# A change to a kernel

A Trainium2 kernel in raw Bass. Each change is traced through the code before it is run; then its result is given, and at the end why.

## The inputs

From the reference program:

~~~python
D_MODEL = 1024
BATCH = 1
SEQ = 1024
DEPTH = 1
N_Q_HEADS = 8
N_KV_HEADS = 2
HEAD_DIM = 64
WINDOW = 128
ATTN_BLOCK = WINDOW
ROPE_THETA = 10000.0
MLSTM_HEADS = 4
MLSTM_HEAD_DIM = 128
MLSTM_CHUNK = 64
CONV_WIDTH = 4
D_FF = -(-8 * D_MODEL // (3 * 256)) * 256
NORM_EPS = 1e-6
ATTN_Q_WIDTH = N_Q_HEADS * HEAD_DIM
ATTN_KV_WIDTH = N_KV_HEADS * HEAD_DIM
MLSTM_WIDTH = MLSTM_HEADS * MLSTM_HEAD_DIM
IN_SPLIT_SIZES = (ATTN_Q_WIDTH, ATTN_KV_WIDTH, ATTN_KV_WIDTH,
                  MLSTM_WIDTH, MLSTM_WIDTH, MLSTM_WIDTH, MLSTM_WIDTH,
                  MLSTM_HEADS, MLSTM_HEADS, D_MODEL, D_MODEL)
IN_WIDTH = sum(IN_SPLIT_SIZES)
RET_HEADS = 8
DSA_HEADS = 8
RET_WIDTH = RET_HEADS * HEAD_DIM
DSA_WIDTH = DSA_HEADS * HEAD_DIM
MIX_WIDTH = RET_WIDTH + DSA_WIDTH
IDX_HEADS = 8
IDX_DIM = 64
TOPK_MAX = 256
RET_CHUNK = 128
Q_BLOCK = 128
D_FF_2 = 2816
CONV_WIDTH_2 = 3
EPS = 1e-6
_drawn_inputs = setup_inputs
def setup_inputs(seed=0):
    out = dict(first_inputs(seed))
    for name, value in second_inputs(seed + 1).items():
        if name != "x":
            out[name + "_2"] = value
    return out
def setup_inputs(seed=0):
    import zlib
    import numpy as np
    out = dict(_drawn_inputs(seed))
    spreads = {}
    factors = {'conv_b': 8.0,
     'attn_sinks': 7.722,
     'mix_norm_post_2': 4.027,
     'ffn_norm_pre_2': 3.753,
     'ffn_norm_post_2': 5.511,
     'conv_b_2': 7.57}
    for name, (base, spread) in spreads.items():
        noise = np.random.default_rng([zlib.crc32(name.encode()), seed]).standard_normal(out[name].shape)
        drawn = base * np.exp(spread * noise) if base else spread * noise
        out[name] = __import__('jax').numpy.asarray(drawn.astype(out[name].dtype))
    for name, factor in factors.items():
        out[name] = (out[name] * factor).astype(out[name].dtype)
    return out
~~~

## The kernel

This version passes the check below. Parts that the changes do not touch are left out, as marked.

~~~python
import itertools
import numpy as np
from contextlib import ExitStack
import concourse.bass as bass
from concourse import mybir
F32 = mybir.dt.float32
R32 = mybir.dt.float32r
I32 = mybir.dt.int32
ALU = mybir.AluOpType
ACT = mybir.ActivationFunctionType
AX = mybir.AxisListType
P = 128
SEQ = 1024
D = 1024
TB = SEQ // P
KD = D // P
HALF = SEQ // 2
# ... lines 18 to 27 left out
OFF_RET, OFF_AQ, OFF_AKV, OFF_IQ, OFF_IK = 0, 2048, 2560, 2688, 3200
# ... lines 29 to 33 left out
        self.eng, self.sem, self.base, self.k, self.i, self.per = eng, sem, 0, 0, None, 0
    def start(self, i, per):
        self.base, self.k, self.i, self.per = self.base + self.k, 0, i, per
    def end(self, trips):
        assert self.k == self.per, (self.k, self.per)
        self.base, self.k, self.i = self.base + trips * self.per, 0, None
# ... lines 40 to 45 left out
        at = self.base + self.k
# ... lines 47 to 49 left out
        self.nc, self.dram, self.n, self.sems, self.cursor = nc, dram, 0, [], 0
        self.base = -(-nc.sbuf_base // 64) * 64
    def sem(self, name):
        self.n += 1
        self.sems.append(self.nc.alloc_semaphore(name=f"{name}_{self.n}"))
        return self.sems[-1]
# ... lines 56 to 59 left out
    def lay(self, kb, name, shape, dt=F32):
        self.n += 1
        return self.nc.alloc_sbuf_tensor_at(f"sb_{name}_{self.n}", shape, dt, offset=self.base + int(kb * 1024))
    def sb(self, scope, name, shape, dt=F32):
        at = self.cursor
# ... lines 65 to 70 left out
    core.cursor = min(core.cursor, at)
class Pair:
    def __init__(self, hi, lo):
        self.hi, self.lo = hi, lo
    def __getitem__(self, i):
        return Pair(self.hi[i], self.lo[i])
# ... lines 77 to 82 left out
    def tile(self, k, t):
        return self.parts[t // 4][:, k, t % 4 * P:(t % 4 + 1) * P]
def multiply(nc, out, stationary, moving, start, stop):
    nc.tensor.matmul(out, stationary.hi, moving.hi, start=start, stop=False)
    nc.tensor.matmul(out, stationary.hi, moving.lo, start=False, stop=False)
    return nc.tensor.matmul(out, stationary.lo, moving.hi, start=False, stop=stop)
# ... lines 89 to 92 left out
def in_chunks(eng, round_, chain=None, per=0):
# ... lines 94 to 108 left out
        wv = dr["w_ada"].rearrange("a (k p) n -> p (a k) n", p=P)
# ... lines 110 to 157 left out
        self.core, self.wt, self.acc, self.modc, self.cst, self.col = core, wt, acc, modc, cst, col
# ... lines 159 to 161 left out
        self.wv = core.dram["w_ada"].rearrange("a (k p) n -> p (a k) n", p=P)
# ... lines 163 to 195 left out
def norm_phase(core, x_sb, h, gain, shift, cst, ms, load=None):
# ... lines 197 to 201 left out
        y_ready, hi_done, root = core.sem("y_ready"), core.sem("hi_done"), core.sem("root")
        turned, val_ready, split_done = core.sem("turned"), core.sem("val_ready"), core.sem("split_done")
# ... lines 204 to 267 left out
        self.nc, self.cst, self.pos, self.cos, self.sin, self.zeros = core.nc, cst, pos, cos, sin, zeros
# ... lines 269 to 302 left out
def rows_phase(core, h, wv, chunks, cos, sin, cst, late=None):
# ... lines 304 to 311 left out
        raw_got = [core.sem(f"raw_got{k}") for k in range(KD)]
        hi_done, split_done, k_used = core.sem("hi_done"), core.sem("split_done"), core.sem("k_used")
        gemm_done, dve_read, act_read = core.sem("gemm_done"), core.sem("dve_read"), core.sem("act_read")
        rr_ready, turned, turn_out, own = core.sem("rr_ready"), core.sem("turned"), core.sem("turn_out"), core.sem("own")
        items = [(c, t) for c in range(len(chunks)) for t in range(TB)]
# ... lines 317 to 471 left out
        self.core, self.nc, self.cst, self.if_rows, self.b_i, self.b_f = core, core.nc, cst, if_rows, b_i, b_f
# ... lines 473 to 477 left out
        (self.turned, self.abs_ready, self.exp_out, self.ln_done, self.rows_ready, self.exp_done, self.g_turned) = (core.sem(n) for n in (
            "gates_turned", "abs_ready", "gate_exp", "ln_done", "gate_rows_ready", "gate_exps", "g_turned"))
# ... lines 480 to 528 left out
        for q, at in enumerate(LANES):
# ... lines 530 to 545 left out
def window_phase(core, at, h, wv, qT, kT, v, sink, yaT, taps, conv_bias, qkT, soT, gates_of, cst):
    nc, lay = core.nc, core.lay
# ... lines 548 to 560 left out
     pv_done, o_read, ot_done, ya_out, own, passed) = (core.sem(n) for n in (
        "tile_done", "base_done", "taps_done", "silu_done", "o_done", "hi_done", "split_done", "s_done", "s_read", "neg_ready", "sunk", "exp_done",
        "t_done", "t_out_act", "t_out_dve", "pv_done", "o_read", "ot_done", "ya_out", "own", "passed"))
    ps = lambda j: core.ps[:, 2 * j:2 * j + 2, :].rearrange("p b n -> p (b n)")
    column = lambda m: OFF_MQK + m * P if m < n_qk else OFF_MO + (m - n_qk) * P if m < M else OFF_GA
    with nc.Block() as block:
# ... lines 567 to 580 left out
        def _(pe):
            def steps(s, first, last):
                m, hf = s // 2, s % 2
                if first == 0:
                    if hf == 0:
                        pe.wait_ge(split_done, m + 1)
                    if m >= 2:
                        if m - 2 < n_qk:
                            pe.wait_ge(taps_done, m - 1)
                        else:
                            pe.wait_ge(o_done, m - 1 - n_qk)
                for k in range(first, last):
                    done = multiply(nc, core.ps[:, 2 * (m % 2) + hf, :], w[:, m % 2, k], h.half(k, hf), k == 0, k == KD - 1)
                if last == KD:
                    done.then_inc(mm_done, 1)
            def scores(u):
# ... lines 597 to 599 left out
                for q in range(4):
                    pair, base = (4 * g + q) // 2, HD * (q % 2)
# ... lines 602 to 703 left out
        def _(act):
# ... lines 705 to 723 left out
            def base(m):
# ... lines 725 to 754 left out
def split_tile(nc, pool, passed, hi_done, count, raw, w, done):
    pool.sem_inc(passed, 1)
    nc.gpsimd.tensor_scalar(w.hi, raw, 1.0, 0.0, ALU.mult, ALU.add).then_inc(hi_done, 1)
    pool.wait_ge(hi_done, count)
    nc.gpsimd.tensor_tensor(w.lo, raw, w.hi.bitcast(F32), ALU.subtract).then_inc(done, 1)
def recurrent_phase(core, at, h, wv, wba, wbm, qT, kT, v, R, gcol, dec, yaT, soT, w_norm, ya, ym, mT, spill, next_w, cst):
    nc, lay = core.nc, core.lay
# ... lines 762 to 777 left out
     ya_lo, ym_hi, ym_lo, own, passed) = (core.sem(n) for n in (
        "gate_done", "sig_done", "hi_done", "split_done", "wb_split", "br_done", "merged", "r_done", "s_done", "k_turned", "inter_done",
        "intra_done", "state_done", "w0_ready", "w_ready", "sw_ready", "kw_ready", "inter_out", "state_ready", "num_read", "h_ready",
        "centred", "squared", "sums", "rooted", "rows_ready", "h_turned", "y_out", "ya_hi", "ya_lo", "ym_hi", "ym_lo", "own", "passed"))
# ... lines 782 to 787 left out
    with nc.Block() as block:
# ... lines 789 to 826 left out
        def _(pool):
# ... lines 828 to 844 left out
            for st in range(STEPS):
# ... lines 846 to 848 left out
                T = at_step(st, 3, 2 * KD, KD + 1)
# ... lines 850 to 858 left out
        def _(pe):
            def gate(s, first, last):
# ... lines 861 to 866 left out
                for k in range(first, last):
                    done = multiply(nc, core.ps[:, hf, :], w[:, T % 2, k], h.half(k, hf), k == 0, k == KD - 1)
# ... lines 869 to 1049 left out
        def _(act):
# ... lines 1051 to 1057 left out
            def weights(n):
                act.wait_ge(w0_ready, n + 1)
                if n:
                    act.wait_ge(sw_ready, n)
                for hd in range(MH):
                    nc.scalar.activation(w1[:, hd], w0[:, hd], ACT.Exp, bias=gcol[:, n, 0, hd:hd + 1]).then_inc(w_ready, 1)
# ... lines 1064 to 1104 left out
class Up:
    def __init__(self, core, at, h, wg, wu, actT, next_w, conv=None):
        self.core, self.nc, self.h, self.sources, self.actT, self.conv = core, core.nc, h, (wg, wu), actT, conv
# ... lines 1108 to 1111 left out
        self.next_w, self.next_lo = next_w, core.lay(raw_at + 4, "next_lo", [P, D], R32)
# ... lines 1113 to 1120 left out
    def first_w(self, n):
# ... lines 1122 to 1137 left out
    def next_first(self):
# ... lines 1139 to 1154 left out
        nc, core, h = self.nc, self.core, self.h
        def first(n, hf, turned=()):
# ... lines 1157 to 1183 left out
    def act(self, act):
        nc, y = self.nc, self.y
        with act.Fori(0, self.rounds) as i:
            for j in range(2):
                act.wait_ge(self.act_done, i * 2 + (j + 1))
                if self.conv:
                    taps, bias = self.conv
                    at = lambda row, s: bass.ds(i * 2 + (row * 2 * FT + s * FT + j), 1)
                    for s in range(2):
                        act.wait_ge(self.mm_done, i * 4 + (2 * j + s + 3))
                        nc.scalar.activation(y[:, j, s], self.banks(j, s), ACT.Identity, scale=taps[:, at(2, s)],
                                             bias=bias[:, at(0, s)]).then_inc(self.base_done, 1)
# ... lines 1196 to 1203 left out
        chain = Chain(dve, self.own)
# ... lines 1205 to 1230 left out
class Closing:
    BANKS = [0, 1, 2, 3, 4, 5, 6, 7, 0, 1, 2, 3, 6, 7, 1, 3]
    def __init__(self, core, at, tile, kt, wv, gain, mix, x_dram, out_dram, cst, h=None, h_gain=None, h_shift=None, late_banks=(5, 7, 1, 3), first=None):
        self.core, self.nc, self.tile, self.kt, self.wv, self.gain, self.mix = core, core.nc, tile, kt, wv, gain, mix
        self.x_dram, self.out_dram, self.cst, self.h, self.h_gain, self.h_shift = x_dram, out_dram, cst, h, h_gain, h_shift
        lay = core.lay
# ... lines 1237 to 1239 left out
        self.late_banks, self.first = late_banks, first
# ... lines 1241 to 1284 left out
    def highs(self, u):
        return 2 * u - (1 if u and self.first else 0)
# ... lines 1287 to 1318 left out
    def sp(self, sp, ahead=None):
# ... lines 1320 to 1345 left out
        first, many = (0, 8) if u < self.kt else (8 + (u - self.kt) // self.kt * 4, 4)
        self.products(pe, u, range(first, first + many)).then_inc(self.k_done, 1)
    def products(self, pe, u, places):
# ... lines 1349 to 1353 left out
        for i in places:
# ... lines 1355 to 1362 left out
            done = multiply(nc, self.core.ps[:, self.BANKS[i], :], self.a[:, self.a_slot(u), t % 4 * P:(t % 4 + 1) * P], w, k == 0, k == kt - 1)
# ... lines 1364 to 1473 left out
    def shape(self, act, n):
# ... lines 1475 to 1478 left out
        self.nc.scalar.activation(self.value(n), self.core.ps[:, self.turn_bank(n), :], ACT.Identity, scale=self.h_gain[:, k:k + 1],
                                  bias=self.h_shift[:, k:k + 1] if self.h_shift is not None else 0.0).then_inc(self.val_ready, 1)
# ... lines 1481 to 1517 left out
        nc, at = self.nc, slice(4 * half, 4 * half + 4)
# ... lines 1519 to 1526 left out
        chain = Chain(pool, self.summed)
# ... lines 1528 to 1548 left out
def close_and_up(core, closing, up):
    with core.nc.Block() as block:
# ... lines 1551 to 1573 left out
        def _(pool):
# ... lines 1575 to 1577 left out
            pool.sem_inc(up.split_done, 2)
# ... lines 1579 to 1581 left out
def close_last(core, closing):
    with core.nc.Block() as block:
# ... lines 1584 to 1597 left out
        def _(act):
            closing.act(act)
# ... lines 1600 to 1606 stand in the diff
    early = COS = 2 * TB * HD
    raw = [lay(base + 4 + 2 * n, f"iq_raw{n}", [P, W]) for n in range(3)]
    wi = Pair(lay(base + 10.5, "iq_w_hi", [P, KD, W], R32), lay(base + 26.5, "iq_w_lo", [P, KD, W], R32))
    ws_raw = lay(base + 70.75, "small_raw", [P, KD, WS])
    ws = Pair(lay(base + 42.5, "small_hi", [P, KD, WS], R32), lay(base + 49, "small_lo", [P, KD, WS], R32))
    rr, turned_by = lay(base + 77, "rotated", [P, 2, W]), lay(base + 83, "rope_sin", [P, W])
    rs = lay(base + 81, "rotated_keys", [P, 2, 4 * HD])
    m1, m2 = lay(base + 85, "key_cos", [P, 2, HD]), lay(base + 85.5, "key_sin", [P, 2, HD])
    q_rows = lay(base + 70.75, "iq_rows", [P, RH, 2, HD], R32)
# ... lines 1616 to 1618 left out
    items = [(I_, 2), (I_, 3)] + [(S_, t) for t in range(TB)] + [(I_, t) for t in range(4, TB)]
    number = {what: n for n, what in enumerate(items)}
    bank = lambda n: (0, 2, 1)[n % 3]
# ... lines 1622 to 1624 left out
    place = {what: n for n, what in enumerate(turns)}
    turn_bank = lambda m: (3, 4, 5)[m % 3] if m < 12 else 3
# ... lines 1627 to 1632 stand in the diff
        "s_done", "relu_done", "added", "own"))
    rotated = {what: n for n, what in enumerate(items)}
    with nc.Block() as block:
        @block.sync
        def _(sp):
            def ahead(u):
                v = u - kt
                if v == 16:
                    sp.wait_ge(closing.a_lo, kt)
                    sp.dma_start(tables[:, 0:COS], tables_dram[:, 0:COS]).then_inc(tables_got, 16)
                if v in range(18, 34, 2):
# ... lines 1644 to 1646 left out
                    sp.dma_start(raw[k % 3][:, :], wv[:, k, OFF_IQ:OFF_IK]).then_inc(raw_got[k % 3], 16)
            closing.sp(sp, ahead)
            sp.wait_ge(closing.k_done, 3 * kt)
            sp.dma_start(ws_raw[:, :, 0:2 * HD], wv[:, :, OFF_AKV:OFF_IQ]).then_inc(small_got, 16)
            sp.dma_start(ws_raw[:, :, 2 * HD:WS], wv[:, :, OFF_IK:W2]).then_inc(small_got, 16)
# ... lines 1652 to 1657 stand in the diff
            def before(n):
                c, t = items[n]
                if n == 2:
                    pe.wait_ge(closing.squared, closing.square_no(14))
                if n >= 3:
                    pe.wait_ge(dve_read, n - 2)
                    if items[n - 3][0] == S_:
                        pe.wait_ge(act_read, 2 * (items[n - 3][1] + 1))
            def steps(n, first, last):
                c, t = items[n]
                for k in range(first, last):
                    if n == 0:
                        pe.wait_ge(wi_lo, k + 1)
                    if (c, t) == (S_, 0):
                        pe.wait_ge(ws_lo, k + 1)
                    w, wide = ((wi, W), (ws, WS))[c]
                    done = multiply(nc, core.ps[:, bank(n), 0:wide], h.tile(k, t), w[:, k], k == 0, k == KD - 1)
                if last == KD:
                    done.then_inc(gemm_done, 1)
# ... lines 1677 to 1681 left out
            def turn(c, t, a=0):
# ... lines 1683 to 1688 left out
                if c == S_:
                    pe.wait_ge(rr_ready, number[c, t] + 1)
# ... lines 1691 to 1772 left out
        def _(dve):
# ... lines 1774 to 1779 left out
            def rope(n):
                c, t = items[n]
                dve.wait_ge(gemm_done, n + 1)
# ... lines 1783 to 1862 left out
        def _(act):
            def ahead(u):
                if u - kt in range(20, 36, 2):
                    k = (u - kt - 20) // 2
                    act.wait_ge(raw_got[k % 3], 16 * (k // 3 + 1))
                    nc.scalar.activation(wi.hi[:, k, :], raw[k % 3][:, :], ACT.Copy).then_inc(wi_hi, 1)
            def parts_high(t):
                act.wait_ge(rr_ready, number[I_, t] + 1)
# ... lines 1871 to 1874 left out
                nc.scalar.activation(q_rows[:, :, 0, :], rr[:, t % 2, :].rearrange("p (h e) -> p h e", e=HD), ACT.Copy).then_inc(q_hi, 1)
# ... lines 1876 to 1886 left out
            def copies(t):
                n = number[S_, t]
                act.wait_ge(dve_read, n + 1)
                nc.scalar.activation(av[:, t, :], core.ps[:, bank(n), HD:2 * HD], ACT.Copy).then_inc(act_read, 1)
                nc.scalar.activation(iw[:, t, :], core.ps[:, bank(n), 3 * HD:WS], ACT.Copy, scale=TINY).then_inc(act_read, 1)
# ... lines 1892 to 1941 left out
        def _(pool):
            def parts_low(t):
                pool.wait_ge(q_hi, t - 1)
                nc.gpsimd.tensor_tensor(q_rows[:, :, 1, :], rr[:, t % 2, :].rearrange("p (h e) -> p h e", e=HD),
                                        q_rows[:, :, 0, :].bitcast(F32), ALU.subtract).then_inc(q_lo, 1)
# ... lines 1947 to 1951 left out
            parts_low(2)
            for n in range(KD, 2 * KD):
# ... lines 1954 to 1959 stand in the diff
NP_ = len(PICKED)
SUMMED = tuple(range(NP_ - 4, NP_))
# ... lines 1962 to 1964 left out
class TopK:
    def __init__(self, core, scope, bias, tops):
        self.core, self.nc, self.bias, self.tops = core, core.nc, bias, tops
        self.cand, self.later, self.fell = (core.sb(scope, n, [P, NP_], I32) for n in ("cand", "later", "fell"))
        self.sign, self.cnt, self.need = (core.sb(scope, n, [P, NP_]) for n in ("sign", "cnt", "need"))
        at = core.cursor
# ... lines 1971 to 1993 left out
    def cut_rows(self, act):
        for j in range(NP_):
            act.wait_ge(self.signed, j + 1)
            high = self.rows(j).bitcast(mybir.dt.bfloat16).rearrange("p (n two) -> p n two", two=2)[:, :, 1:2]
            self.nc.scalar.activation(mask_of(self.tops, j).unsqueeze(2), high, ACT.Copy).then_inc(self.cut, 1)
    def compared(self, j, n):
        return mask_of(self.tops, j) if n < TOP_STEPS else self.rows(j)
    def compare(self, dve, chain, n):
        nc, at = self.nc, self.value(self.cand)
        if n == 0:
            dve.wait_ge(self.cut, NP_)
# ... lines 2005 to 2019 left out
    def decide(self, dve, chain, n):
        nc = self.nc
        dve.wait_ge(chain.sem, chain.base + chain.k)
# ... lines 2023 to 2036 left out
        self.nc.scalar.activation(self.span(self.gt, j), self.span(self.gt, j), ACT.Copy, accum_out=self.cnt[:, j:j + 1]).then_inc(self.summed, 1)
# ... lines 2038 to 2045 left out
    def mark(self, pool, j):
        nc, e = self.nc, self.span(self.eq, j)
        pool.wait_ge(self.chosen, j + 1)
        nc.gpsimd.tensor_tensor(e, e, self.span(self.gt, j), ALU.add).then_inc(self.marked, 1)
        pool.wait_ge(self.marked, 2 * j + 1)
        nc.gpsimd.tensor_scalar(self.rows(j), e, -1.0, -NEG, ALU.add, ALU.mult).then_inc(self.marked, 1)
class Retention:
    def __init__(self, core, scope, mixT, qT, v_d, k_d, kr, vr, gr, sw, cst):
        self.core, self.nc, self.cst, self.mixT, self.qT = core, core.nc, cst, mixT, qT
# ... lines 2055 to 2088 left out
        nc, ps, vr = self.nc, self.core.ps, self.heads(self.vr[:, r % 2, :])
# ... lines 2090 to 2147 left out
    def gated(self, dve, chain, r, act_read, silu_at):
# ... lines 2149 to 2159 left out
        dve.sem_inc(self.st_ready, 1)
# ... lines 2161 to 2165 left out
Q_, K_, V_, G_, A_ = range(5)
STEPS = [max(n - 1, 0) for n in range(4 * TB)] + [BITS] * 11
class Sparse:
    def __init__(self, core, at, small_at, q_tiles, k_parts, av, bias, attT, cst, marked):
        lay = core.lay
        self.core, self.nc, self.q_tiles, self.k_parts, self.av, self.bias, self.attT, self.cst = core, core.nc, q_tiles, k_parts, av, bias, attT, cst
# ... lines 2172 to 2191 left out
        for at in range(0, SPAN[t], HALF):
# ... lines 2193 to 2226 left out
    def turn_rows(self, pe, t):
        pe.wait_ge(self.o_ready, t + 1)
        if t:
            pe.wait_ge(self.at_out, t)
        for j in range(4):
            last = self.nc.tensor.transpose(self.core.ps[:, self.out_bank(t), j * P:(j + 1) * P], self.ob[:, t % 4, 2 * j:2 * j + 2, :], self.cst["ident"])
        last.then_inc(self.ot_done, 1)
    def maximum(self, dve, chain, u):
# ... lines 2235 to 2238 left out
        bank = self.score_bank(u)
# ... lines 2240 to 2242 left out
        dve.sem_inc(self.s_free, 1)
# ... lines 2244 to 2283 left out
        self.nc.scalar.activation(self.attT[:, :, t * P:(t + 1) * P], self.core.ps[:, self.out_bank(t), :].rearrange("p (j q) -> p j q", q=P),
                                  ACT.Copy).then_inc(self.at_out, 1)
# ... lines 2286 to 2292 stand in the diff
    N = len(items)
    W = 512
    with ExitStack() as scope:
        top = TopK(core, scope, bias, tops)
        w = Pair(core.sb(scope, "w_hi", [P, KD, W], R32), core.sb(scope, "w_lo", [P, KD, W], R32))
        raw, rr = core.sb(scope, "w_raw", [P, 4, W]), core.sb(scope, "rotated", [P, 2, W])
        turned_by = core.sb(scope, "rope_sin", [P, W])
        ret = retention_of(core, scope)
        att = sparse_of(top.marked)
        bank = lambda n: n % 3 if n < A_ * TB else n % 2
        next_got, next_hi, next_done, passed = (core.sem(n) for n in ("next_got", "next_hi", "next_done", "passed"))
        raw_got = [core.sem(f"raw_got{k}") for k in range(4)]
        spilled = [core.sem(f"spilled{j}") for j in range(2)]
        (hi_done, lo_done, k_used, gemm_done, dve_read, act_read, rr_ready, turned, turn_out, own,
         q_hi, q_lo, q_turned, q_out) = (core.sem(n) for n in ("hi_done", "lo_done", "k_used", "gemm_done", "dve_read", "act_read", "rr_ready", "turned",
# ... lines 2308 to 2314 left out
        roped, rows_no = [0], [0]
# ... lines 2316 to 2318 left out
        def product(eng, n):
# ... lines 2320 to 2322 left out
            else:
                eng.wait_ge(gemm_done, c * (TB - 1) + t + 1)
        def row_slot_free(eng, n):
# ... lines 2326 to 2333 left out
            elif c == K_ and t < 2:
                eng.wait_ge(turned, place[Q_, TB - 2 + t] + 1)
            else:
                eng.wait_ge(spilled[m % 2], 16 * ((m - 2 - TB) // 2 + 1))
        with nc.Block() as block:
            @block.sync
            def _(sp):
                def weights(c, first, last):
                    for k in range(first, last):
                        n = c * KD + k
# ... lines 2344 to 2350 stand in the diff
                        if c == K_:
                            sp.wait_ge(rr_ready, roped[n])
                        else:
                            sp.wait_ge(act_read, t + 1)
                        sp.dma_start(spill[c - K_][0, t * P:(t + 1) * P, :], rr[:, rows_no[n - 1] % 2, :]).then_inc(spilled[rows_no[n - 1] % 2], 16)
                    if n == N:
                        break
                    c, t = items[n]
                    if (c, t) == (V_, 5) or c == G_ and 0 < t < TB - 1:
                        if c == V_:
                            sp.wait_ge(top.masked, TOP_STEPS * len(SUMMED) + 1)
# ... lines 2362 to 2367 left out
                sp.wait_ge(k_used, (A_ + 1) * KD)
                sp.dma_start(next_raw, next_w).then_inc(next_got, 16)
            @block.tensor
            def _(pe):
                def steps(n, first, last):
                    c, t = items[n]
# ... lines 2374 to 2380 stand in the diff
                            done.then_inc(gemm_done, 1)
                def turn_rows(n):
                    c, t = items[n]
                    pe.wait_ge(rr_ready, roped[n + 1])
                    for j in range(4):
                        last = nc.tensor.transpose(core.ps[:, 3, j * P:(j + 1) * P], rr[:, rows_no[n] % 2, j * P:(j + 1) * P], cst["ident"])
                    return last
# ... lines 2388 to 2397 left out
                def attending(n, t):
                    first, second = EARLY[t] if t in EARLY else ((), ())
# ... lines 2400 to 2415 left out
                def unit(u):
                    if (u + 2) % RH == 0 and u + 2 < TB * RH:
                        pe.wait_ge(q_out, (u + 2) // RH + 1)
                    if u + 2 == 4 * RH:
                        pe.wait_ge(dve_read, roped[N])
# ... lines 2421 to 2427 left out
                def bank_free(n):
                    last = n - 3 if items[n][0] != A_ else n - 2
                    if n >= 3:
                        if items[last][0] in (V_, G_):
                            pe.wait_ge(act_read, last - 2 * TB + 1)
                        else:
                            pe.wait_ge(dve_read, roped[last + 1])
                def pair(n, first, last):
                    for k in range(first, last):
                        steps(n, k, k + 1)
                        steps(n + 1, k, k + 1)
                for n, (c, t) in enumerate(items):
# ... lines 2440 to 2468 left out
                    elif c == A_:
                        if t < 3:
                            turn_free((G_, TB - 3 + t))
                            ret.turn_outputs(pe, TB - 3 + t).then_inc(turned, 1)
                        if t == 0:
                            ret.outputs(pe, TB - 1)
                        if t == 0:
# ... lines 2476 to 2486 stand in the diff
                    unit(u)
                    if u in (16, 20):
                        turn_parts(TB - 2 + (u == 20))
                    if u == 23:
                        pe.wait_ge(dve_read, roped[N])
# ... lines 2492 to 2496 left out
            def _(dve):
                chain = Chain(dve, own)
                ret.begin(dve, chain)
                top.begin(dve, chain)
                def rope(n):
                    c, t = items[n]
# ... lines 2503 to 2508 stand in the diff
                    hi = sin[:, t:t + 1, HD // 2:HD].to_broadcast([P, RH, HD // 2])
                    chain.note(nc.vector.tensor_tensor(a, src, co, ALU.mult))
# ... lines 2511 to 2518 stand in the diff
                    elif n and items[n - 1][0] == G_:
                        ret.gated(dve, chain, items[n - 1][1], act_read, TB + items[n - 1][1] + 1)
                for n in range(N + 1):
                    for at, s in enumerate(range(STEPS[n], STEPS[n + 1])):
                        top.compare(dve, chain, s)
# ... lines 2524 to 2531 left out
                    if n < N and items[n][0] == G_:
                        ret.decay(dve, items[n][1])
# ... lines 2534 to 2541 stand in the diff
                        top.add_up(dve, chain, j)
                    for u in first[1:]:
                        att.rows_of(dve, chain, u)
                    if j in range(NP_):
                        top.choose(dve, chain, j)
                    for u in second[0:1]:
                        att.rows_of(dve, chain, u)
                    if j == -1:
                        dve.wait_ge(turned, place[G_, TB - 3] + 1)
                    if j + 1 in range(NP_):
                        top.above_at(dve, chain, j + 1)
                    for u in second[1:]:
                        att.rows_of(dve, chain, u)
                for u in range(LATE, TB * RH):
                    att.rows_of(dve, chain, u)
# ... lines 2557 to 2569 stand in the diff
                        ret.age(pool, r - 1)
                        ret.roots(pool, r - 1)
# ... lines 2572 to 2586 stand in the diff
                pool.wait_ge(next_done, 1)
            @block.scalar
            def _(act):
# ... lines 2590 to 2596 stand in the diff
                def turn_done(what):
                    act.wait_ge(turned, place[what] + 1)
# ... lines 2599 to 2603 left out
                def parts_high(t):
                    act.wait_ge(rr_ready, roped[A_ * TB + t + 1])
                    if t:
                        act.wait_ge(q_turned, t)
                    nc.scalar.activation(q_rows[:, :, 0, :], rr[:, rows_no[A_ * TB + t] % 2, :].rearrange("p (h e) -> p h e", e=HD),
                                         ACT.Copy).then_inc(q_hi, 1)
                def parts_out(t):
# ... lines 2611 to 2617 stand in the diff
                    if c == G_:
                        turn_done((K_, t))
                        ret.keys_out().then_inc(turn_out, 1)
                        if t >= 3:
                            turn_done((G_, t - 3))
# ... lines 2623 to 2636 left out
                    if c == V_:
                        product(act, n)
                        row_slot_free(act, n)
                        nc.scalar.activation(rr[:, rows_no[n] % 2, :], core.ps[:, n % 3, :], ACT.Copy).then_inc(act_read, 1)
                    if c == G_:
                        product(act, n)
                        if t >= 3:
                            act.wait_ge(turned, place[G_, t - 3] + 1)
# ... lines 2645 to 2647 left out
                    first, second = EARLY[n - A_ * TB] if n - A_ * TB in EARLY else ((), ())
# ... lines 2649 to 2653 left out
                    for u in second[0:1]:
                        att.probs_of(act, u)
                    if 0 <= n - 2 - A_ * TB < TB - 2:
# ... lines 2657 to 2663 stand in the diff
                        att.probs_of(act, u)
                for u in range(LATE, TB * RH):
# ... lines 2666 to 2679 left out
    out, at = {}, 0
# ... lines 2681 to 2684 left out
def block_kernel(nc, dram, out, const_names, ret_names):
    tile_of = lambda w: w.rearrange("a (k p) n -> p (a k) n", p=P)
# ... lines 2687 to 2689 left out
    H, FREE, X = 7.5, 7.5 + 64, 7.5 + 160
    with ExitStack() as ctx:
        core = Core(nc, dram)
        core.ps = ctx.enter_context(nc.psum_tensor("psum", [P, 8, 512], F32))
        lay = core.lay
# ... lines 2695 to 2712 left out
        w_in, w_in_2 = tile_of(dram["w_in"]), tile_of(dram["w_in_2"])
        cos, sin = lay(FREE + 32.5, "cos", [P, TB, HD]), lay(FREE + 34.5, "sin", [P, TB, HD])
# ... lines 2715 to 2743 left out
        recurrent_phase(core, dict(raw=FREE + 98, w=w_tiles, wb_raw=FREE + 32.5, wb=FREE + 52.5, sg=(FREE + 62, FREE + 134.25), work=FREE + 122, sq=FREE + 52.5),
# ... lines 2745 to 2747 left out
                        nc.dram_tensor("gates_kept", [2 * KD, P, HALF], F32, kind="Internal").ap(), tile_of(dram["w_out"])[:, 0, :], cst)
# ... lines 2749 to 2758 left out
        tables = lay(FREE, "tables", [P, wide_of(ret_names)])
        tab = views(tables, ret_names)
        cos, sin = (tab[n].rearrange("p (t e) -> p t e", t=TB) for n in ("cos2", "sin2"))
        cst2 = {**cst, **tab}
        closing = Closing(core, dict(raw=H + 32, w=H + 40, gain=H + 56, small=H + 60, a=(FREE + 88, FREE + 128), val=FREE + 11, x=(H, None)),
                          lambda k, hf: actT[:, hf, k, :], FT, tile_of(dram["w_ffn_down"]), post[:, 1], rows, stream[0], stream[1], cst,
                          h, col("mix_norm_pre_2"), None, late_banks=(6, 7), first=up.next_first())
        bias = lay(FREE + 42.5, "bias", [P, sum(SPAN)])
# ... lines 2767 to 2773 stand in the diff
        kr, vr = (lay(FREE + 26.5 + 4 * n, name, [P, 2, RH * HD]) for n, name in enumerate(("k_rows", "v_rows2")))
        gr = [lay(FREE + kb, f"gate_rows{n}", [P, RH * HD]) for n, kb in enumerate((34.5, 36.5, 79.375))]
        sw = lay(FREE + 38.5, "scores", [P, 2, 4, P])
        spill = [nc.dram_tensor(f"spill{n}", [1, SEQ, RH * HD], F32, kind="Internal").ap() for n in range(2)]
        q_rows = lay(FREE + 4, "q_rows", [P, RH, 2, HD], R32)
        q_tiles = [lay(FREE + at, f"q_tile{n}", [P, RH, P], R32) for n, at in enumerate((26.5, 30.5, 34.5, 38.5, 113.375, 117.375, 127.375, 131.375))]
        work_at(FREE + 70.75)
        attT = lay(FREE + 96, "attended", [P, 4, SEQ])
        next_raw = lay(H + 32, "next_raw", [P, 2, HALF])
        next_first = Pair(lay(FREE + 81.5, "next_hi", [P, 2, HALF], R32), lay(FREE + 85.5, "next_lo", [P, 2, HALF], R32))
# ... lines 2784 to 2790 stand in the diff
                          tile_of(dram["w_out_2"]), col("mix_norm_post_2"), lay(FREE + 26.5, "rows_mid2", [P, TB, D]),
                          stream[1], stream[2], cst, h, col("ffn_norm_pre_2"), None, first=next_first[:, :])
        w_up = tile_of(dram["w_up_2"])
        up = Up(core, (FREE + 96, FREE + 112, FREE + 120, FREE + 74.5), h, w_up[:, :, 0:FF], w_up[:, :, FF:2 * FF], actT,
                tile_of(dram["w_down_2"])[:, 0, :], (col("conv_w_2"), col("conv_b_2")))
# ... lines 2796 to 2802 left out
def shape_constants():
# ... lines 2804 to 2816 left out
    cos, sin = np.cos(ang), np.sin(ang)
# ... lines 2818 to 2829 left out
def kernel(**inputs):
# ... lines 2831 to 2845 left out
    dram = {n: nc.dram_tensor(f"in_{n}", a.shape, _mybir.dt.from_np(a.dtype), kind="ExternalInput").ap() for n, a in arrays.items()}
# ... lines 2847 to 2850 left out
~~~

## The check

Each version is built for the chip and then run in the instruction-level simulator with its race detector on. The run must end, and the outputs must be finite and agree with the reference within bounds. A version can fail by a data race, a semaphore race, a deadlock, NaN or inf, wrong values, a read of memory that it has not written, or a refusal by the build. The simulator fills memory that was never written with NaN and refuses most reads of bytes that still belong to an earlier tile.

## Change 1, to the kernel above

~~~diff
--- before.py
+++ after.py
@@ -1600,7 +1600,7 @@
         @block.gpsimd
         def _(pool):
             closing.pool(pool)
-def scores_phase(core, closing, h, wv, base, tables, tables_dram, cos, sin, cst, k_hi, k_lo, av, iw, bias):
+def scores_phase(core, closing, h, wv, base, tables, tables_dram, cos, sin, cst, k_hi, k_lo, av, iw, bias, first_raw, first_w):
     nc, lay = core.nc, core.lay
     W, WS = 512, 2 * HD + HD + RH
     kt = closing.kt
@@ -1627,6 +1627,7 @@
     parts_no = {what: n for n, what in enumerate(w for w in turns if w[0] == I_)}
     raw_got = [core.sem(f"iq_raw_got{n}") for n in range(3)]
     small_got, tables_got, rest_got = core.sem("small_got"), core.sem("tables_got"), core.sem("rest_got")
+    first_got, first_hi, first_done, passed = (core.sem(n) for n in ("first_got", "first_hi", "first_done", "passed"))
     (wi_hi, wi_lo, ws_hi, ws_lo, gemm_done, dve_read, act_read, rr_ready, q_hi, q_lo, turned, turn_hi, keys_out, parts_out_done, s_done, relu_done, added,
      own) = (core.sem(n) for n in (
         "wi_hi", "wi_lo", "ws_hi", "ws_lo", "item_done", "dve_read", "act_read", "rr_ready", "iq_hi", "iq_lo", "parts_turned", "turn_hi", "keys_out", "parts_out",
@@ -1652,6 +1653,8 @@
             closing.store(sp, 1)
             sp.wait_ge(wi_lo, KD)
             sp.dma_start(tables[:, COS:], tables_dram[:, COS:]).then_inc(rest_got, 16)
+            sp.wait_ge(gemm_done, len(items))
+            sp.dma_start(first_raw[:, :, :], wv[:, 0:2, OFF_RET:OFF_RET + W]).then_inc(first_got, 16)
             sp.wait_ge(rest_got, 16)
         @block.tensor
         def _(pe):
@@ -1954,6 +1957,9 @@
                 closing.high(pool, n)
             for t in range(3, TB):
                 parts_low(t)
+            pool.wait_ge(first_got, 16)
+            split_tile(nc, pool, passed, first_hi, 1, first_raw[:, :, :], first_w[:, :, :], first_done)
+            pool.wait_ge(first_done, 1)
 SPAN = [(t + 1) * P for t in range(TB)]
 AT = [sum(SPAN[:t]) for t in range(TB)]
 PICKED = range(TOPK // P, TB)
@@ -2286,7 +2292,7 @@
 EARLY = {4: ((), (0, 1)), 5: ((2, 3), (4, 5)), 6: ((6, 7), (8, 9)), 7: ((10, 11), (12, 13))}
 LATE = 14
 ROWS_AFTER = {23: 0, 25: 1, 27: 2, 33: 3, 41: 4, 49: 5, 57: 6}
-def spread_phase(core, h, wv, cos, sin, cst, bias, retention_of, spill, q_rows, q_tiles, tops, sparse_of, next_w, next_raw, next_first):
+def spread_phase(core, h, wv, cos, sin, cst, bias, retention_of, spill, q_rows, q_tiles, tops, sparse_of, first_w, next_w, next_raw, next_first):
     nc = core.nc
     starts = [OFF_RET, OFF_RET + 512, OFF_RET + 1024, OFF_RET + 1536, OFF_AQ]
     items = [(c, t) for c in range(5) for t in range(TB)]
@@ -2344,7 +2350,7 @@
                         if n >= 4:
                             sp.wait_ge(lo_done, n - 3)
                         sp.dma_start(raw[:, n % 4, :], wv[:, k, starts[c]:starts[c] + W]).then_inc(raw_got[n % 4], 16)
-                weights(0, 0, KD)
+                weights(0, 2, KD)
                 for n in range(N + 1):
                     if n and items[n - 1][0] in (K_, V_):
                         c, t = items[n - 1]
@@ -2374,7 +2380,7 @@
                     for k in range(first, last):
                         if t == 0:
                             pe.wait_ge(lo_done, c * KD + k + 1)
-                        done = multiply(nc, core.ps[:, bank(n), :], h.tile(k, t), w[:, k], k == 0, k == KD - 1)
+                        done = multiply(nc, core.ps[:, bank(n), :], h.tile(k, t), first_w[:, k] if c == Q_ and k < 2 else w[:, k], k == 0, k == KD - 1)
                         if t == TB - 1:
                             done.then_inc(k_used, 1)
                         elif k == KD - 1:
@@ -2476,11 +2482,21 @@
                             pair(n, 0, KD)
                         if t >= 2:
                             attending(n, t)
-                    elif c == Q_ or t > 1:
+                    elif c == Q_ and t == 0:
+                        steps(0, 0, 2)
+                        steps(1, 0, 2)
+                        pair(0, 2, KD - 2)
+                        steps(0, KD - 2, KD)
+                        steps(1, KD - 2, KD)
+                    elif c == Q_ and t == 2:
+                        steps(n, 0, 4)
+                        turn_rows(0).then_inc(turned, 1)
+                        steps(n, 4, KD)
+                    elif t > 1:
                         steps(n, 0, KD)
                     elif t == 0:
                         pair(n, 0, KD)
-                    if n and items[n - 1][0] == Q_:
+                    if n > 1 and items[n - 1][0] == Q_:
                         turn_free(items[n - 1])
                         turn_rows(n - 1).then_inc(turned, 1)
                 for u in range(LATE, TB * RH):
@@ -2503,6 +2519,8 @@
                     product(dve, n)
                     src = core.ps[:, bank(n), :].rearrange("p (h e) -> p h e", e=HD)
                     row_slot_free(dve, n)
+                    if roped[n]:
+                        dve.wait_ge(rr_ready, roped[n])
                     a, b = (x.rearrange("p (h e) -> p h e", e=HD) for x in (rr[:, rows_no[n] % 2, :], turned_by[:, :]))
                     co = cos[:, t:t + 1, :].to_broadcast([P, RH, HD])
                     lo = sin[:, t:t + 1, 0:HD // 2].to_broadcast([P, RH, HD // 2])
@@ -2511,8 +2529,8 @@
                     chain.note(nc.vector.tensor_tensor(b[:, :, 0:HD // 2], src[:, :, HD // 2:HD], lo, ALU.mult))
                     chain(nc.vector.tensor_tensor(b[:, :, HD // 2:HD], src[:, :, 0:HD // 2], hi, ALU.mult))
                     dve.sem_inc(dve_read, 1)
-                    chain(nc.vector.tensor_tensor(a, a, b, ALU.add))
-                    dve.sem_inc(rr_ready, 1)
+                    if c == A_:
+                        nc.vector.tensor_tensor(a, a, b, ALU.add).then_inc(rr_ready, 1)
                 def beside(n):
                     if n and items[n - 1][0] in (Q_, K_, A_):
                         rope(n - 1)
@@ -2534,8 +2552,8 @@
                     r = n - 1 - G_ * TB
                     if 0 <= r < TB:
                         ret.scaled(dve, r)
-                    j = n - A_ * TB - 2
-                    first, second = EARLY[j + 2] if j + 2 in EARLY else ((), ())
+                    j = n - A_ * TB - 1
+                    first, second = EARLY[j + 1] if j + 1 in EARLY else ((), ())
                     for u in first[0:1]:
                         att.rows_of(dve, chain, u)
                     if j in range(NP_):
@@ -2557,13 +2575,26 @@
                 att.scaled(dve, chain, TB - 1)
             @block.gpsimd
             def _(pool):
-                def lows(c):
-                    for k in range(KD):
+                def add_turned(n):
+                    pool.wait_ge(dve_read, roped[n + 1])
+                    a = rr[:, rows_no[n] % 2, :]
+                    nc.gpsimd.tensor_tensor(a, a, turned_by[:, :], ALU.add).then_inc(rr_ready, 1)
+                def lows(c, first=0, last=KD):
+                    for k in range(first, last):
                         n = c * KD + k
                         pool.wait_ge(hi_done, n + 1)
                         nc.gpsimd.tensor_tensor(w.lo[:, k, :], raw[:, n % 4, :], w.hi[:, k, :].bitcast(F32), ALU.subtract).then_inc(lo_done, 1)
-                for c in range(4):
-                    lows(c)
+                pool.sem_inc(hi_done, 2)
+                pool.sem_inc(lo_done, 2)
+                lows(Q_, 2)
+                for c in (Q_, K_):
+                    for t in range(TB - 2):
+                        add_turned(c * TB + t)
+                    lows(c + 1, 0, 4)
+                    add_turned(c * TB + TB - 2)
+                    lows(c + 1, 4, KD)
+                    add_turned(c * TB + TB - 1)
+                lows(G_)
                 for r in range(TB):
                     ret.decays(pool, r, turned, place[K_, r])
                     if r:
@@ -2572,15 +2603,14 @@
                 lows(A_)
                 ret.age(pool, TB - 1)
                 ret.roots(pool, TB - 1)
-                for n in range(A_ * TB + 1, N + 2):
-                    t = n - 1 - A_ * TB
+                for t in range(TB):
+                    n = A_ * TB + t + 1
+                    if t in range(NP_):
+                        top.mark(pool, t)
                     if t < TB:
                         pool.wait_ge(q_hi, t + 1)
                         nc.gpsimd.tensor_tensor(q_rows[:, :, 1, :], rr[:, (rows_no[n - 1]) % 2, :].rearrange("p (h e) -> p h e", e=HD),
                                                 q_rows[:, :, 0, :].bitcast(F32), ALU.subtract).then_inc(q_lo, 1)
-                    j = n - A_ * TB - 2
-                    if j in range(NP_):
-                        top.mark(pool, j)
                 pool.wait_ge(top.marked, 2 * NP_)
                 pool.wait_ge(next_got, 16)
                 split_tile(nc, pool, passed, next_hi, 1, next_raw, next_first, next_done)
@@ -2590,7 +2620,7 @@
                 def highs(c, first, last):
                     for k in range(first, last):
                         n = c * KD + k
-                        act.wait_ge(raw_got[n % 4], 16 * (n // 4 + 1))
+                        act.wait_ge(raw_got[n % 4], 16 * (n // 4 + n % 4 // 2))
                         if c:
                             act.wait_ge(k_used, (c - 1) * KD + k + 1)
                         nc.scalar.activation(w.hi[:, k, :], raw[:, n % 4, :], ACT.Copy).then_inc(hi_done, 1)
@@ -2611,7 +2641,7 @@
                     act.wait_ge(q_turned, t + 1)
                     src = core.ps[:, 2:4, :].rearrange("p b (h q) -> p (b h) q", q=P)
                     nc.scalar.activation(q_tiles[t][:, :, :], src, ACT.Copy).then_inc(q_out, 1)
-                highs(0, 0, KD)
+                highs(0, 2, KD)
                 top.cut_rows(act)
                 for n in range(N):
                     c, t = items[n]
@@ -2657,7 +2687,7 @@
                         parts_out(n - 2 - A_ * TB)
                     if 0 <= n - 1 - A_ * TB < TB - 1:
                         parts_high(n - 1 - A_ * TB)
-                    j = n - A_ * TB - 1
+                    j = n - A_ * TB
                     if j in range(NP_):
                         top.sum_above(act, j)
                     for u in second[1:]:
@@ -2767,7 +2797,9 @@
         k_hi, k_lo = ([lay(FREE + a, f"{name}_{kind}", [P, SEQ], R32) for name, a in (("ak", a), ("ik", b))]
                       for kind, a, b in (("hi", 64.5, 128), ("lo", 60.5, 132)))
         av, iw = lay(FREE + 68.5, "av", [P, TB, HD]), lay(FREE + 70.5, "iw", [P, TB, RH])
-        scores_phase(core, closing, h, w_in_2, FREE, tables, dram["tables"], cos, sin, cst2, k_hi, k_lo, av, iw, bias)
+        first_w = Pair(*(lay(FREE + at, name, [P, 2, HALF], R32) for name, at in (("first_hi", 81.375), ("first_lo", 38.5))))
+        scores_phase(core, closing, h, w_in_2, FREE, tables, dram["tables"], cos, sin, cst2, k_hi, k_lo, av, iw, bias,
+                     lay(FREE + 10.5, "first_raw", [P, 2, HALF]), first_w)
         k_parts = Pair(k_hi[0][:, :], k_lo[0][:, :])
         retT = lay(FREE + 10.5, "mixed", [P, 2, 4, HALF])
         rqT = lay(FREE + 10.5, "rqT", [P, 2, 4, HALF])
@@ -2784,7 +2816,7 @@
         spread_phase(core, h, w_in_2, cos, sin, cst2, bias,
                      lambda core, scope: Retention(core, scope, retT, rqT, spill[1], spill[0], kr, vr, gr, sw, cst2),
                      spill, q_rows, q_tiles, lay(FREE + 26.5, "tops", [P, AT[TB - 1] + SPAN[TB - 1] - AT[PICKED[0]]], mybir.dt.bfloat16), lambda marked: Sparse(core, H, FREE + 135.5, q_tiles, k_parts, av, bias, attT, cst2, marked),
-                     tile_of(dram["w_out_2"])[:, 0, :].rearrange("p (c n) -> p c n", c=2), next_raw[:, :, :], next_first[:, :])
+                     first_w, tile_of(dram["w_out_2"])[:, 0, :].rearrange("p (c n) -> p c n", c=2), next_raw[:, :, :], next_first[:, :])
         core.renew_sems()
         closing = Closing(core, dict(raw=H + 32, w=H + 40, gain=H + 56, small=H + 60, a=(FREE + 58.5, FREE + 66.5), val=FREE + 90.5, x=(H, FREE + 2.5)),
                           lambda k, hf: retT[:, hf, k, :] if k < 4 else attT[:, k - 4, hf * HALF:(hf + 1) * HALF], KD,
~~~

### Trace

1. The diff, hunk by hunk.
 - `scores_phase` gains `first_raw, first_w` and four semaphores. SP gains a wait on `gemm_done` and a load; Pool gains a `split_tile`.
 - `spread_phase` takes `first_w`; `weights(0, 2, KD)` and `highs(0, 2, KD)` skip k=0,1.
 - `steps` reads `first_w[:, k]` for Q_ with k<2. PE pairs items 0 and 1 and moves `turn_rows(0)` inside item 2.
 - `rope` gains a wait on `rr_ready`. The final add moves to Pool for Q_ and K_; A_ keeps it on DVE.
 - DVE's and ACT's `j` shift by one.
 - Pool is reordered, with `sem_inc(hi_done, 2)` and `sem_inc(lo_done, 2)`; `mark(t)` precedes the low parts. The `raw_got` threshold changes.
 - `block_kernel` lays `first_hi` at FREE+81.375, `first_lo` at +38.5 and `first_raw` at +10.5.

2. Is the new load in `scores_phase` safe in memory? `first_raw` is 2·512·4 = 4 KiB, 10.5 to 14.5, inside `iq_w_hi` (10.5 to 26.5). `first_lo`, 38.5 to 42.5, is the tail of `iq_w_lo`. Both are read by PE for items of kind I_. There are 2+8+4 = 14 items, and `sp.wait_ge(gemm_done, len(items))` holds the load until the last product. The Trainium skill's TensorE page says MATMULs complete in program order, so the count covers the earlier reads. Lines 1616 to 1618 could place another buffer there; they are left out.

3. `first_hi` spans 81.375 to 85.375, over `rotated_keys` (81 to 83), `rope_sin` (83 to 85) and the head of `key_cos` (85 to 85.5). Item 13 is (I_, 7), so DVE still uses `rope_sin` after `gemm_done` reaches 14. Can Pool overwrite it early? Pool first runs `parts_low(7)`, which waits `q_hi` >= 6. The sixth `q_hi` follows ACT's `rr_ready` wait for (I_, 7), hence DVE's finished rotation. The S_ work of DVE is earlier in its stream. PE's key transposes lie in left-out lines; items S_ end at n=9, four before the last product.

4. Is `first_w` complete and visible? `split_tile` writes hi, waits, writes lo, and `pool.wait_ge(first_done, 1)` closes the block's Pool stream. Shapes are [P,2,512] throughout, the same form as `next_raw`/`next_first`. The source columns `OFF_RET:OFF_RET + W` equal `starts[0]`.

5. Survival into `spread_phase`: `first_lo` coincides with `sw` (38.5 to 42.5), which is retention scratch for later stages. `first_hi` lies beside `gr[2]` (79.375 to 81.375). If `w` spans 32 KiB ending at 113.375, where q_tile 4 starts, it begins at 81.375, so `first_hi` would be `w.hi[:, 0:2]` itself. The next overwrite, `highs(1, ...)`, waits `k_used` >= k+1, given only by Q_ item 7. `tops` (26.5 to 34.75) misses both.

6. Raw slot counts. Loads start at n=2. Slot 2: n=2 gives 0+1 = 1, n=6 gives 1+1 = 2. Slot 0: n=4 gives 1, n=8 gives 2. Slot 1: n=5 gives 1. Last, n=39: 9+1 = 10; slot 3 takes 3,7,...,39, ten loads. SP's `lo_done` wait n-3: n=4 needs 1, met by the `sem_inc`, with slot 0 unused; n=6 needs 3, the real low of n=2.

7. Can `hi_done` be met by the wrong increment? Pool adds 2, then waits 3 for n=2. ACT can post n=2 and n=3 before that `sem_inc`. But Pool's own addition precedes its wait, so 3 always includes ACT's first increment. ACT's third, n=4, needs a load that waits on `lo_done`, itself after Pool's `hi_done` addition. PE's `lo_done` waits 1 and 2 rest on the pre-increment, and 3 on Pool's product. The values are sound; two engines do increment one semaphore without mutual order.

8. PE trips. n=0: items 0 and 1 take k=0,1; `pair(0, 2, KD - 2)` takes k=2..5; then 6,7 for each. Each item gets eight k in order, start at 0, stop at 7, in banks 0 and 1. Item 1 does not wait on `lo_done`, yet each of its k follows item 0's. At n=1 neither `elif t > 1` nor `t == 0` matches. At n=2, `turn_rows(0)` writes bank 3 while item 2 is in bank 2. The later turn runs for n>1, giving item 1. The order of `turned` stays 0, 1, 2. `turn_free` for item 0 is skipped; as the first turn it has no predecessor.

9. Split rope. DVE's products end with `chain(...)`, then `sem_inc(dve_read, 1)`. The earlier code's DVE add stood on that same wait. Pool waits `dve_read` >= `roped[n+1]`: 1 for item 0, 16 for the last K_. `turned_by` is single: rope(n) waits `rr_ready` >= `roped[n]`, so item 1 waits for add 0, item 8 for add 7. For A_, the add's `then_inc(rr_ready, 1)` is waited by the next rope, and the first A_ waits for 16. All readers of `rr` use `rr_ready`.

10. Does Pool's order deadlock? After adds 0..5, `lows(K_, 0, 4)` needs `highs(K_)`, which need `k_used` 1..4 from item 7. Item 7 needs `dve_read` 5 and the turn of item 5, needing `rr_ready` 6: available. `turn_rows(6)` comes after item 7 and needs add 6, after these lows. That closes provided ACT issues the four highs before waiting on turn 6; those ACT lines are left out. The second half, k=4..7, follows add 6, and `pair(8)` then `turn_rows(7)` follow. For K_, rope(13) needs the spill of item 11; SP's placement of the V_ loads is left out too.

11. Selection shift. DVE n=32: j=-1, waits the turn of (G_,5), which PE issues at n=32 before `outputs(TB-1)`; then `above_at(0)`. ACT n=32 runs `sum_above(0)`. DVE n=33: `add_up(0)`, `choose(0)`, `above_at(1)`. The pair keeps its alignment. Do the comparisons end in time? `STEPS[32]` is BITS, so the last ones run at n=31. `EARLY[j + 1]` is still indexed by n - A_*TB. At n=37 rows 2,3 precede `choose(4)`, all in tile 0.

12. Pool's `mark(t)` waits for `chosen` t+1 at DVE n=33+t; the low parts of t then follow. Units up to 13 need tiles 0 and 1, whose parts follow marks 0 and 1 at n=33 and 34, well before unit 6 at n=38. NP_ is 6, so 12 `marked` increments match `2 * NP_`.

13. Weighing. No printed line yields a fault. The riskiest new access is the `rr`/`turned_by` handover between DVE and Pool, closed by `dve.wait_ge(rr_ready, roped[n])` and `pool.wait_ge(dve_read, roped[n + 1])`. What remains is the interleave of Pool's lows with ACT's highs, and the shared `hi_done`. The forecast is that the version passes.

Verdict before the run: it passes the check (chance of passing: 64 in 100).

### Result

The version passed the check. It also gave the right result on a Trainium2 chip.

## Why change 1 passed

A near version failed with a data race:

~~~text
RaceCondition: Single-core race (core 0)
WRITE(sb_tops_407_12163) without proper synchronization with prior op READ(sb_first_hi_331_8460) which is PE instruction #7373, but this WRITE is only synchronized with PE instructions through #7324.
Prior Instruction I-12397 :  PE Matmult out=[dt.float32@psum_set+1024:[[4096, 128], [1, 512]]] in=[dt.float32r@sb_first_hi_331_8460_set:[[1024, 128], [1, 512]], dt.float32r@sb_h_hi0_12_60_set+256:[[4096, 128], [1, 128]]] start_tensor_calc=True stop_tensor_calc=False tile_size=(128, 128) tile_position=(0, 0) 
[cut]
~~~

From that version to this one:

~~~diff
--- before.py
+++ after.py
@@ -2798,5 +2798,5 @@
                       for kind, a, b in (("hi", 64.5, 128), ("lo", 60.5, 132)))
         av, iw = lay(FREE + 68.5, "av", [P, TB, HD]), lay(FREE + 70.5, "iw", [P, TB, RH])
-        first_w = Pair(*(lay(FREE + at, name, [P, 2, HALF], R32) for name, at in (("first_hi", 34.5), ("first_lo", 38.5))))
+        first_w = Pair(*(lay(FREE + at, name, [P, 2, HALF], R32) for name, at in (("first_hi", 81.375), ("first_lo", 38.5))))
         scores_phase(core, closing, h, w_in_2, FREE, tables, dram["tables"], cos, sin, cst2, k_hi, k_lo, av, iw, bias,
                      lay(FREE + 10.5, "first_raw", [P, 2, HALF]), first_w)
~~~

The place that could break is the home of `first_hi`. PE reads `first_w[:, k]` for k below 2 through all eight Q_ items, so nothing may write those bytes until item 7 has used them.

`tops` starts at FREE+26.5 and holds 4608 - 384 = 4224 bf16 values, 8448 bytes, so it ends at 34.75 (taking TOPK as 256). The near version put `first_hi` at 34.5 to 38.5, sharing 256 bytes with it.

The message pairs a write of `sb_tops` with a PE read of `sb_first_hi` from its first byte into `psum@+1024`, bank 2, with start set. That is k=0 of item 2: bank 2 serves items 2 and 5, and the stationary operand's column offset of 256 is t % 4 = 2, where item 5 would have 128. The writer is likely ACT's `cut_rows`, whose printed waits are `raw_got` in `highs(0, 2, KD)` and `signed`; neither waits for PE's reads of `first_w`.

At 81.375 the buffer clears `tops` and starts where `gr[2]` ends. There it likely coincides with the first two blocks of `w.hi`. `highs(0, 2, KD)` skips those, and the next writes wait `k_used` at `(c - 1) * KD + k + 1`, which item 7 posts after reading each k. The deciding rule, that every overwrite must be ordered after the last read, is shown by the message.

The trace in hindsight. Step 5 decided it: "`tops` (26.5 to 34.75) misses both" rules out exactly the overlap that broke the near version, and the `k_used` wait covers the later overwrite of `first_hi`. The body of `decay`, which writes `sw` over `first_lo`, with its own wait on PE, is not in the printed lines.

One false step, 9: "All readers of `rr` use `rr_ready`". The V_ spill on SP waits `act_read` at t + 1, because ACT writes those rows; Pool's low parts wait `q_hi`.

Steps 2, 3, 5, 8 and 10 lean partly on left-out lines: other buffers, key transposes, the start of `w`, `turn_free`, and the order of ACT's highs and SP's V_ loads. The pass settles these for the simulator, including step 10's deadlock doubt and step 7's shared `hi_done`. The separate chip run gave the right result.

To carry over. When a prefetched operand is laid by hand at a fixed offset so that it lives into the next phase, compute the byte end of every buffer that phase writes, and find for each overlap the wait that follows the operand's last read.
